# A change to a kernel

A Trainium2 kernel in raw Bass. Each change is traced through the code before it is run; then its result is given, and at the end why.

## The inputs

From the reference program:

~~~python
D_MODEL = 1024
BATCH = 1
SEQ = 512
DEPTH = 2
MLA_HEADS = 4
MLA_Q_LORA = 384
MLA_KV_LORA = 256
MLA_NOPE_DIM = 128
MLA_ROPE_DIM = 64
MLA_V_DIM = 128
MLA_WIDTH = MLA_HEADS * MLA_V_DIM
ROPE_THETA = 10000.0
Q_BLOCK = 128
MLSTM_HEADS = 4
MLSTM_HEAD_DIM = 64
MLSTM_WIDTH = MLSTM_HEADS * MLSTM_HEAD_DIM
MLSTM_CONV = 5
MLSTM_CHUNK = 64
FNET_GROUPS = 4
FNET_GROUP_DIM = 64
FNET_WIDTH = FNET_GROUPS * FNET_GROUP_DIM
MIX_WIDTH = MLA_WIDTH + MLSTM_WIDTH + FNET_WIDTH
IN_SPLITS = (MLA_Q_LORA, MLA_KV_LORA, MLA_ROPE_DIM, MLSTM_WIDTH, MLSTM_WIDTH, MLSTM_WIDTH, 4 * MLSTM_HEADS, FNET_WIDTH)
D_IN = MLA_Q_LORA + MLA_KV_LORA + MLA_ROPE_DIM + 3 * MLSTM_WIDTH + 4 * MLSTM_HEADS + FNET_WIDTH
D_FF = 2816
PLE_DIM = 256
EPS = 1e-6
HEAD_DIM = 64
A_Q_HEADS = 8
A_KV_HEADS = 2
WINDOW = 128
ROPE_DIM = HEAD_DIM // 4
ROPE_THETA_2 = 500000.0
B_HEADS = 4
B_DK = 64
B_DV = 64
C_HEADS = 4
C_DK = 64
C_DV = 64
CONV_WIDTH = 4
CHUNK = 64
C_CONV_CH = C_HEADS * (2 * C_DK + C_DV)
def setup_inputs(seed=0):
    out = dict(first_inputs(seed))
    for name, value in second_inputs(seed + 1).items():
        if name != "x":
            out[name + "_2"] = value
    return out
def setup_inputs(seed=0):
    import zlib
    import numpy as np
    out = dict(_drawn_inputs(seed))
    spreads = {}
    factors = {'ffn1_norm': 4.462,
     'mix_norm': 2.796,
     'mla_q_norm': 8.0,
     'mla_kv_norm': 8.0,
     'mlstm_conv_b': 2.794,
     'mlstm_i_bias': 8.0,
     'mlstm_head_norm': 8.0,
     'mlstm_skip': 8.0,
     'fnet_b': 3.896,
     'ffn2_norm': 5.568,
     'ple_gate_norm': 8.0,
     'ple_post_norm': 4.555,
     'norm_mix_2': 2.685,
     'attn_q_norm_2': 8.0,
     'attn_k_norm_2': 8.0,
     'attn_sinks_2': 200.0,
     'hgrn_out_norm_2': 7.925,
     'gdn_a_log_2': 3.366,
     'gdn_out_norm_2': 7.901,
     'norm_ffn_2': 5.479}
    for name, (base, spread) in spreads.items():
        noise = np.random.default_rng([zlib.crc32(name.encode()), seed]).standard_normal(out[name].shape)
        drawn = base * np.exp(spread * noise) if base else spread * noise
        out[name] = __import__('jax').numpy.asarray(drawn.astype(out[name].dtype))
    for name, factor in factors.items():
        out[name] = (out[name] * factor).astype(out[name].dtype)
    return out
~~~

## The kernel

This version passes the check below. Parts that the changes do not touch are left out, as marked.

~~~python
import math
from contextlib import ExitStack
import numpy as np
import concourse.bass as bass
from concourse import mybir
F32 = mybir.dt.float32
F32R = mybir.dt.float32r
I32 = mybir.dt.int32
ALU = mybir.AluOpType
ACT = mybir.ActivationFunctionType
AX = mybir.AxisListType
P = 128
S = 512
ST = S // P
# ... lines 15 to 19 left out
HD = 64
# ... lines 21 to 85 left out
def pack(columns):
    where, at = {}, 0
# ... lines 88 to 93 left out
    for names in (BLOCK1, BLOCK2):
        at = common
# ... lines 96 to 100 left out
    for name, a in columns.items():
        dst, base = (second, common) if name in BLOCK2 else (first, 0)
        at = where[name][0] - base
# ... lines 104 to 110 left out
def columns_of(table):
    at, out = 0, {}
# ... lines 113 to 120 left out
def program(nc, t, where, ctx):
    def sb(name, shape, dt=F32):
        return ctx.enter_context(nc.sbuf_tensor(name, shape, dt))
# ... lines 124 to 143 left out
    ps = [ctx.enter_context(nc.psum_tensor(f"ps{i}", [P, S], F32)) for i in range(8)]
    V, A, T, G = nc.vector, nc.scalar, nc.tensor, nc.gpsimd
# ... lines 146 to 160 left out
    class Stage:
        last = None
        count = 0
# ... lines 164 to 167 left out
        def sem(self, name):
            if name not in self.sems:
                self.sems[name] = self.held.enter_context(nc.semaphore(f"{name}_{Stage.count}"))
            return self.sems[name]
# ... lines 172 to 194 left out
    class Order:
        def __init__(self, eng, sem):
            self.eng, self.sem, self.count = eng, sem, 0
# ... lines 198 to 201 left out
        def done(self, ins):
            self.tick(ins)
            self.eng.wait_ge(self.sem, self.count)
# ... lines 205 to 219 left out
    def C(name, rows=None, a=0, b=None):
        at, width, r = where[name]
# ... lines 222 to 228 left out
    def col(l, table, name, k=0, rows=P):
        at, width = table[name]
# ... lines 231 to 238 left out
    def split_products(bank, lhs_hi, lhs_lo, rhs_hi, rhs_lo, kt, before=None, first=True, last=True):
# ... lines 240 to 247 left out
        def __init__(self, name, at, kt=DT):
            self.hi = aliased(name + "_hi", [P, kt, S], at)
            self.lo = aliased(name + "_lo", [P, kt, S], at + kt * S)
    class Ring:
        def __init__(self, items):
# ... lines 253 to 256 left out
            self.high_done, self.low_done, self.used = [ctx.enter_context(nc.semaphore(s)) for s in
# ... lines 258 to 266 left out
        def clear(self, sp):
            for sem in self.landed + [self.high_done, self.low_done, self.used]:
# ... lines 269 to 279 left out
        def high(self, act, n):
# ... lines 281 to 286 left out
            if n >= HL:
                act.wait_ge(self.used, n - HL + 1)
            A.activation(self.hi[:, n % HL, 0:size], raw[:, n % RAW, 0:size], ACT.Copy).then_inc(self.high_done, 1)
# ... lines 290 to 355 left out
    class Emit:
# ... lines 357 to 359 left out
        def act(self, act, k):
            if self.dst:
                A.activation(self.dst.hi[:, k, :], h[:, k, :], ACT.Copy, scale=self.gains[k]).then_inc(self.high, 1)
# ... lines 363 to 383 left out
    class ShiftEmit(Emit):
        def __init__(self, st, tag, gains, shifts, dst, whole):
            super().__init__(st, tag, gains, dst)
            self.shifts, self.whole = shifts, whole
            self.sums, self.rooted, self.scaled = [st.sem(tag + n) for n in ("_sums", "_rooted", "_scaled")]
# ... lines 389 to 395 left out
        def pe(self, pe):
            self.summed(pe)
            T.matmul(ps[6][:, :], ones(P), hsq[:, :], start=True, stop=True).then_inc(self.sums, 1)
        def act_finish(self, act):
            act.wait_ge(self.sums, 1)
            A.activation(root, ps[6][:, :], ACT.Sqrt, scale=1.0 / D, bias=self.bias()).then_inc(self.rooted, 1)
            for k in range(DT):
                act.wait_ge(self.scaled, k + 1)
                A.activation(self.dst.hi[:, k, :], self.whole[:, k, :], ACT.Copy).then_inc(self.high, 1)
# ... lines 405 to 414 left out
    class Rstd:
        def __init__(self, st, tag, source):
            self.source = source
            self.shifted = isinstance(source, ShiftEmit)
            self.sums, self.rooted, self.inverted = [st.sem(tag + n) for n in ("_sums", "_rooted", "_inverted")]
        def pe(self, pe, consts=None):
            if consts:
                pe.wait_ge(consts, 16)
            if not self.shifted:
                self.source.summed(pe)
                T.matmul(ps[6][:, :], ones(P), hsq[:, :], start=True, stop=True).then_inc(self.sums, 1)
        def act(self, act):
            if not self.shifted:
                act.wait_ge(self.sums, 1)
                A.activation(root, ps[6][:, :], ACT.Sqrt, scale=1.0 / D, bias=C("eps")).then_inc(self.rooted, 1)
        def dve(self, dve):
            if not self.shifted:
                dve.wait_ge(self.rooted, 1)
            V.reciprocal(R[:, :], root).then_inc(self.inverted, 1)
            dve.wait_ge(self.inverted, 1)
    class Norm:
        def __init__(self, st, name, src, dst, gains, width, space, bank, lhs=None):
# ... lines 437 to 448 left out
            self.inverted = st.sem(name + "_inverted")
# ... lines 450 to 480 left out
        def invert(self, dve):
            dve.wait_ge(self.rooted, 1)
            V.reciprocal(self.rstd, self.root).then_inc(self.inverted, 1)
        def dve_finish(self, dve):
            dve.wait_ge(self.inverted, 1)
# ... lines 486 to 521 left out
    class Tables:
# ... lines 523 to 528 left out
        def act_condition(self, act):
            at = cg["cond"][0]
            A.activation(parg[:, at:at + DT], parg[:, at:at + DT], ACT.Silu).then_inc(self.cond_ready, 1)
# ... lines 532 to 584 left out
    class Adaptive:
        def __init__(self, st, l, half):
            self.l, self.half = l, half
            self.landed, self.scaled, self.added, self.used, self.summed = [
                st.sem(f"a{l}{half}_{n}") for n in ("landed", "scaled", "added", "used", "summed")]
        def sp(self, sp, n):
            if n:
                sp.wait_ge(self.used, n)
            sp.dma_start(aw.rearrange("p a n -> p (a n)"), t["ada"][self.l, n + NADA * self.half, :, :]).then_inc(self.landed, 16)
        def pool(self, pool):
            for n in range(NADA):
# ... lines 596 to 610 left out
                pool.sem_inc(self.used, 1)
# ... lines 612 to 619 left out
    class Embed:
        def __init__(self, st, l):
            self.l = l
            self.done, self.copied, self.squares, self.added = [st.sem("e_" + n) for n in ("done", "copied", "squares", "added")]
            self.sums, self.rooted, self.inverted = [st.sem("e_" + n) for n in ("sums", "rooted", "inverted")]
        def pe(self, pe, n):
            ring.ready(pe, n)
            for j in range(DT):
# ... lines 628 to 633 left out
                split_products(ps[4 + j % 2][:, :], w_(ring.hi), w_(ring.lo), p_[0], p_[1], 2) \
                    .then_inc(self.done if j < DT - 1 else ring.used, 1 if j < DT - 1 else 3)
        def pe_sum(self, pe):
            pe.wait_ge(self.added, DT)
            T.matmul(ps[7][:, :], ones(P), e_sum, start=True, stop=True).then_inc(self.sums, 1)
        def act(self, act, n):
            for j in range(DT):
                if j < DT - 1:
                    act.wait_ge(self.done, j + 1)
                else:
                    act.wait_ge(ring.used, n + 3)
                A.activation(e_at[:, j, :], ps[4 + j % 2][:, :], ACT.Copy).then_inc(self.copied, 1)
# ... lines 646 to 649 left out
        def act_root(self, act):
            act.wait_ge(self.sums, 1)
            A.activation(e_rstd, ps[7][:, :], ACT.Sqrt, scale=1.0 / D, bias=C("eps")).then_inc(self.rooted, 1)
# ... lines 653 to 660 left out
        def dve_invert(self, dve):
            dve.wait_ge(self.rooted, 1)
            V.reciprocal(e_rstd, e_rstd).then_inc(self.inverted, 1)
            dve.wait_ge(self.inverted, 1)
# ... lines 665 to 667 left out
    class FeedForward:
        def __init__(self, st, tag, x, hid, source, emit, scales, adaptive=None, embed=None, tables=None, consts=None, store=False):
# ... lines 670 to 689 left out
        def pe(self, pe):
            n = self.n0
            for c, (t0, nt) in enumerate(CHUNKS):
                for j in range(t0, t0 + nt):
                    for a in range(2):
# ... lines 695 to 697 left out
                        split_products(ps[2 * (j % 2) + a][:, :], ring.tile(ring.hi, n), ring.tile(ring.lo, n),
                                       lambda k: self.x.hi[:, k, :], lambda k: self.x.lo[:, k, :], DT,
                                       self.source.tile_wait(pe) if n == self.n0 else None).then_inc(ring.used, 1)
# ... lines 701 to 708 left out
                for o in range(DT):
# ... lines 710 to 714 left out
                    split_products(ps[4 + o % 2][:, :], ring.tile(ring.hi, n), ring.tile(ring.lo, n),
                                   lambda k: self.hid.hi[:, k, :], lambda k: self.hid.lo[:, k, :], nt,
                                   (lambda k: pe.wait_ge(self.hid_ready, t0 + k + 1)) if o == 0 else None).then_inc(ring.used, 1)
# ... lines 718 to 755 left out
        def dve(self, dve):
            n = self.n0
            for c, (t0, nt) in enumerate(CHUNKS):
                for j in range(t0, t0 + nt):
# ... lines 760 to 762 left out
                    dve.wait_ge(ring.used, n + 1)
# ... lines 764 to 766 left out
                    dve.wait_ge(ring.used, n + 2)
# ... lines 768 to 790 left out
                for o in range(DT):
                    dve.wait_ge(ring.used, n + 1)
# ... lines 793 to 856 left out
    class ProjectOut:
        AHEAD = 4
        BANKS = (4, 5, 2, 3, 4, 5, 4, 5)
        def __init__(self, st, emit, late, gates=None):
# ... lines 861 to 875 left out
        def pe(self, pe):
# ... lines 877 to 882 left out
            for j in range(self.AHEAD):
                self.part(pe, j, self.late.tiles, False, True).then_inc(ring.used, 1)
            for j in range(self.AHEAD, DT):
                ring.ready(pe, self.n0 + j)
                pe.wait_ge(self.h_updated, j - 3 if j < 6 else j - 1)
                self.part(pe, j, self.order, True, True).then_inc(ring.used, 1)
            if isinstance(self.emit, ShiftEmit):
                self.emit.pe(pe)
        def act_high(self, act, i):
            A.activation(ys.hi[:, self.order[i], :], yv[:, self.order[i], :], ACT.Copy).then_inc(self.high, 1)
# ... lines 893 to 918 left out
        def dve(self, dve):
# ... lines 920 to 931 left out
            for j in range(DT):
                dve.wait_ge(ring.used, self.n0 + j + 1)
# ... lines 934 to 940 left out
    class GateEmbed:
# ... lines 942 to 949 left out
        def pe(self, pe):
            for j in range(DT):
# ... lines 952 to 957 left out
                split_products(ps[4 + j % 2][:, :], ring.tile(ring.hi, n), ring.tile(ring.lo, n),
                               lambda k: self.x.hi[:, k, :], lambda k: self.x.lo[:, k, :], DT,
                               self.source.tile_wait(pe) if j == 0 else None).then_inc(ring.used, 1)
# ... lines 961 to 975 left out
        def dve(self, dve):
            for j in range(DT):
# ... lines 978 to 980 left out
                dve.wait_ge(ring.used, self.n0 + j + 1)
# ... lines 982 to 991 left out
    class FinalShift(ShiftEmit):
# ... lines 993 to 1005 left out
        def act(self, act, k):
            if k == 0:
                act.wait_ge(self.weights, 2)
            A.activation(sq[:, k % 2, :], h[:, k, :], ACT.Square, scale=final_w[:, k:k + 1]).then_inc(self.squares, 1)
# ... lines 1010 to 1014 left out
    class FinalNorm:
# ... lines 1016 to 1018 left out
        def act(self, act, j):
# ... lines 1020 to 1026 left out
            if j == 9:
                act.wait_ge(self.summed, 1)
                A.activation(rope_tmp, ps[5][:, :], ACT.Sqrt, scale=1.0 / D, bias=C("eps")).then_inc(self.rooted, 1)
        def dve(self, dve, j):
# ... lines 1031 to 1038 left out
            if j == 10:
                dve.wait_ge(self.rooted, 1)
                V.reciprocal(rope_tmp, rope_tmp).then_inc(self.inverted, 1)
# ... lines 1042 to 1045 left out
        def pool(self, pool):
            pool.wait_ge(self.inverted, 1)
# ... lines 1048 to 1063 left out
    class Project:
# ... lines 1065 to 1071 left out
        def pe(self, pe):
            for j in range(self.count):
# ... lines 1074 to 1077 left out
                split_products(ps[j % 4][:, :], ring.tile(ring.hi, n), ring.tile(ring.lo, n),
                               lambda k: self.x.hi[:, k, :], lambda k: self.x.lo[:, k, :], DT,
                               self.source.tile_wait(pe) if j == 0 else None).then_inc(ring.used, 1)
# ... lines 1081 to 1089 left out
            for i in range(4):
# ... lines 1091 to 1097 left out
                mm.then_inc(ring.used, 1)
# ... lines 1099 to 1108 left out
        def dve_rows(self, dve):
            dve.wait_ge(self.row_rooted, 1)
            V.reciprocal(rowsum[:, 1, :], rowsum[:, 0, :]).then_inc(self.rows_inverted, 1)
        def act_rows(self, act, parts):
            act.wait_ge(self.rows_inverted, 1)
            act.wait_ge(ring.used, self.n0 + self.count + 4)
# ... lines 1115 to 1117 left out
        def dve_finish(self, dve, parts):
            dve.wait_ge(self.rows_inverted, 1)
            dve.wait_ge(ring.used, self.n0 + self.count + 4)
# ... lines 1121 to 1123 left out
    class Project1(Project):
        def __init__(self, st, l, m, x, source, space):
# ... lines 1126 to 1132 left out
            vz = m[8]
# ... lines 1134 to 1137 left out
        def sp(self, sp):
            y, cq, ckv, kr, mx, mo, gi, gf, vz, uq, ukv = self.m
# ... lines 1140 to 1154 left out
        def act(self, act):
            y, cq, ckv, kr, mx, mo, gi, gf, vz, uq, ukv = self.m
# ... lines 1157 to 1176 left out
        def dve(self, dve):
            y, cq, ckv, kr, mx, mo, gi, gf, vz, uq, ukv = self.m
            dst = [cq[:, 0, :], cq[:, 1, :], cq[:, 2, :], ckv[:, 0, :], ckv[:, 1, :], mx[:, 0, 2:2 + S], mx[:, 1, 2:2 + S],
                   mo[:, 0, :], mo[:, 1, :], kr, kr_tmp]
            for j in range(self.count):
# ... lines 1182 to 1188 left out
                dve.wait_ge(ring.used, self.n0 + j + 1)
# ... lines 1190 to 1207 left out
    def mixer1_buffers():
# ... lines 1209 to 1212 left out
        vz = m.get(ST, 640)
# ... lines 1214 to 1236 left out
    def mixer1_attention(l, m, work):
        y, cq, ckv, kr, mx, mo, gi, gf, vz, uq, ukv = m
# ... lines 1239 to 1249 left out
        with Stage() as st:
            done, copied = st.sem("done"), st.sem("copied")
            turned, rotated = st.sem("turned"), st.sem("rotated")
            scores_ready, negmax_ready, exp_ready = st.sem("scores_ready"), st.sem("negmax_ready"), st.sem("exp_ready")
            probs_ready, pT_ready, pT_copied = st.sem("probs_ready"), st.sem("pT_ready"), st.sem("pT_copied")
# ... lines 1255 to 1262 left out
            def _(pe):
                for j in range(14):
                    if j >= 4:
                        pe.wait_ge(copied, j - 3)
                    bank = ps[j % 4][:, :]
# ... lines 1268 to 1288 left out
                for m in range(N + 3):
# ... lines 1290 to 1298 left out
                    if 2 <= m < N + 2:
                        g = m - 2
                        pe.wait_ge(probs_ready, g + 1)
# ... lines 1302 to 1316 left out
            def _(act):
                for j in range(14):
                    if j == 2:
                        act.wait_ge(gate_in, 1)
                        A.activation(soft[0:36, :], absf[0:36, :], ACT.Exp, scale=-1.0).then_inc(gate_out, 1)
                        act.wait_ge(gate_out, 1)
                        A.activation(soft[0:36, :], soft[0:36, :], ACT.Ln, bias=C("one", 36)).then_inc(gate_out, 1)
                    if j == 10:
                        act.wait_ge(gate_in, 2)
                        A.activation(M[0:36, :], M[0:36, :], ACT.Exp, scale=-1.0).then_inc(gate_out, 1)
# ... lines 1327 to 1333 left out
                    A.activation(dst, ps[j % 4][:, :], ACT.Copy).then_inc(copied, 1)
# ... lines 1335 to 1340 left out
                for m in range(N):
# ... lines 1342 to 1346 left out
                    if m % ST == 3 and m >= ST:
                        hd = m // ST - 1
                        act.wait_ge(y_ready, hd + 1)
                        A.activation(y[:, hd, :], ps[4 + hd % 2][:, :], ACT.Copy).then_inc(y_copied, 1)
                act.wait_ge(y_ready, H)
                A.activation(y[:, H - 1, :], ps[4 + (H - 1) % 2][:, :], ACT.Copy).then_inc(y_copied, 1)
            @st.block.vector
            def _(dve):
# ... lines 1355 to 1375 left out
                for m, (dst, src) in enumerate(((rows_a, a), (rows_m, F), (rows_t, M))):
# ... lines 1377 to 1385 left out
                for m in range(N + 3):
# ... lines 1387 to 1398 left out
                    if 1 <= m <= N:
                        g = m - 1
                        dve.wait_ge(exp_ready, g + 1)
                        order.done(V.reciprocal(inv[:, g:g + 1], total[:, g:g + 1]))
                        V.tensor_scalar(prob[:, g % 3, :], prob[:, g % 3, :], inv[:, g:g + 1], None, ALU.mult) \
                         .then_inc(probs_ready, 1)
    def mixer1_mlstm(l, m, work, spectrum):
        part, spec, second, dft, fw = spectrum
        y, cq, ckv, kr, mx, mo, gi, gf, vz, uq, ukv = m
        sp_ = work.copy()
        conv, xc, qk, ws, absf, soft, lf, F, a, M, rows_a, rows_m, rows_t, acol = mlstm_buffers(sp_)
        qks = sp_.get(2, 2, ST, S)
        wgt = sp_.get(4, S)
        thr, larger = conv, absf
        dens, nums = [sp_.get(S), second[:, 0, :]], [sp_.get(S), second[:, 1, :]]
        hsum = sp_.get(2, S)
        groups = [(p, d, e) for p in range(2) for d in range(2) for e in range(2)]
        steps = [(g, j) for g in range(8) for j in (range(ST) if groups[g][1] == 0 else range(ST - 1, -1, -1))]
        NP = 4
        PIECE = S // 4
        sums = lambda q, e: ps[e if q == 2 else 5 + e]
        def head(a_, p, e, cols):
            return qk[64 * e:64 * e + 64, a_, p, cols]
        def span(g, j):
            return slice(j * P, S) if groups[g][1] == 0 else slice(0, (j + 1) * P)
        with Stage() as st:
            dft_landed, dft_done, dft_copied = st.sem("dft_landed"), st.sem("dft_done"), st.sem("dft_copied")
            evacuated = st.sem("evacuated")
            qk_done, qk_copied = st.sem("qk_done"), st.sem("qk_copied")
            m_spread, arg_ready, exp_ready = st.sem("m_spread"), st.sem("arg_ready"), st.sem("exp_ready")
            weighted, wgt_ready = st.sem("weighted"), st.sem("wgt_ready")
            used, t_spread, thr_ready, dir_ready = st.sem("used"), st.sem("t_spread"), st.sem("thr_ready"), st.sem("dir_ready")
            bounded, inverted = st.sem("bounded"), st.sem("inverted")
# ... lines 1432 to 1435 left out
            def fourier(pe, j, k):
                bank = ps[4][:, :]
# ... lines 1438 to 1444 left out
                if j < 4:
                    mm = T.matmul(bank, vz[:, k, 384 + c * P:384 + (c + 1) * P], dft[:, j % 2, k, :], start=(k == 0), stop=(k == last))
                elif j < 6:
                    mm = T.matmul(bank, C("dft_s") if k else C("dft_c"), part[:, c, k, :], start=(k == 0), stop=(k == last))
                else:
                    mm = T.matmul(bank, fw[:, c, :], spec[:, c, :], start=True, stop=True)
                if k == last:
                    mm.then_inc(dft_done, 1)
            def fourier_copy(act, j):
                act.wait_ge(dft_done, j + 1)
                if j < 6:
                    ins = A.activation(part[:, j // 2, j % 2, :] if j < 4 else spec[:, j - 4, :], ps[4][:, :], ACT.Copy)
# ... lines 1457 to 1459 left out
            def scores(pe, m):
# ... lines 1461 to 1463 left out
                T.matmul(ps[m % 2][:, :], head(1, p, hh, slice(jj * P, (jj + 1) * P)), head(0, p, hh, slice(0, S)),
                         start=True, stop=True).then_inc(qk_done, 1)
            def scores_copy(act, m):
                act.wait_ge(qk_done, m + 1)
                A.activation(qks[:, m // 8, m % 2, m // 2 % ST, :], ps[m % 2][:, :], ACT.Copy).then_inc(qk_copied, 1)
            def spread(pe, g):
                p, d, e = groups[g]
# ... lines 1471 to 1475 left out
            def _(pe):
# ... lines 1477 to 1480 left out
                for s_, (g, j) in enumerate(steps):
                    p, d, e = groups[g]
                    q, k = g // 2, s_ % ST
                    if s_ < 2:
                        scores(pe, 4 + 2 * s_)
                        scores(pe, 5 + 2 * s_)
# ... lines 1487 to 1497 left out
                    else:
# ... lines 1499 to 1501 left out
                        if e == 0:
                            if q:
                                pe.wait_ge(thr_ready, q)
                            T.matmul(ps[7][:, :], pick_pair(36, 5 * d + p), rows_t[0:36, :], start=True, stop=True).then_inc(t_spread, 1)
                    if k == 0:
                        if q == 2:
                            pe.wait_ge(qk_copied, 16)
                        elif q:
                            pe.wait_ge(evacuated, e + 1 if q == 1 else e + 3)
# ... lines 1511 to 1518 stand in the diff
                    act.wait_ge(dir_ready, q - 1)
                top, bottom = slice(0, HD), slice(HD, P)
# ... lines 1521 to 1526 stand in the diff
                    scores_copy(act, m)
                for s_, (g, j) in enumerate(steps):
                    p, d, e = groups[g]
                    q, k = g // 2, s_ % ST
                    act.wait_ge(arg_ready, s_ + 1)
                    A.activation(wgt[:, s_ % 4, span(g, j)], wgt[:, s_ % 4, span(g, j)], ACT.Exp).then_inc(exp_ready, 1)
                    if s_ < 2:
                        scores_copy(act, 4 + 2 * s_)
                        scores_copy(act, 5 + 2 * s_)
                    if k < 2 and 1 <= g <= 4:
                        scores_copy(act, 6 + 2 * g + k)
                    if k == 0 and e == 1:
                        act.wait_ge(t_spread, q + 1)
                        if q >= 2:
                            act.wait_ge(dir_ready, q - 1)
# ... lines 1542 to 1552 stand in the diff
                order.done(V.scalar_tensor_tensor(out=larger, in0=dens[q % 2], scalar=-1.0, in1=thr[:, q % 2, :],
                                                  op0=ALU.mult, op1=ALU.max))
                V.tensor_tensor(dens[q % 2], dens[q % 2], larger, ALU.max).then_inc(bounded, 1)
                dve.wait_ge(bounded, q + 1)
            def invert(dve, q, cols):
                V.reciprocal(dens[q % 2][:, cols], dens[q % 2][:, cols]).then_inc(inverted, 1)
            @st.block.vector
            def _(dve):
                order = Order(dve, st.sem("dve_order"))
                for s_ in range(len(steps) + 1):
                    if s_ < len(steps):
                        g, j = steps[s_]
                        p, d, e = groups[g]
                        r = span(g, j)
                        if s_ % ST == 0:
                            dve.wait_ge(m_spread, g + 1)
                        if s_ >= 4:
                            dve.wait_ge(used, s_ - 3)
                        rc = 32 * d + 2 * p + e
                        V.tensor_scalar(wgt[:, s_ % 4, r], ps[2 + g % 2][:, r], acol[:, j, rc:rc + 1], 0.0, ALU.add, ALU.min) \
                         .then_inc(arg_ready, 1)
                    if s_ >= 1:
                        g, j = steps[s_ - 1]
                        p, d, e = groups[g]
                        r = span(g, j)
                        dve.wait_ge(exp_ready, s_)
                        dve.wait_ge(qk_copied, 8 * p + 2 * j + e + 1)
                        wx = wgt[:, (s_ - 1) % 4, :]
                        V.tensor_tensor(wx[:, r], wx[:, r], qks[:, p, e, j, r], ALU.mult).then_inc(weighted, 1)
                    q, i = divmod(s_, 2 * ST)
                    if 1 <= q < NP and i == 2:
                        bound(dve, order, q - 1)
# ... lines 1585 to 1596 stand in the diff
                for s_, (g, j) in enumerate(steps):
                    d = groups[g][1]
                    wx = wgt[:, s_ % 4, j * P:(j + 1) * P]
                    pool.wait_ge(weighted, s_ + 1)
                    G.tensor_tensor(wx, wx, C("upto") if d == 0 else C("from"), ALU.mult).then_inc(wgt_ready, 1)
                    q, i = divmod(s_, 2 * ST)
                    if q and i == 2 * ST - 1:
                        q -= 1
                        p, d = divmod(q, 2)
                        pool.wait_ge(inverted, 4 * q + 4)
                        if d == 0:
                            G.tensor_tensor(hsum[:, p, :], nums[q % 2], dens[q % 2], ALU.mult).then_inc(dir_ready, 1)
                        else:
                            order.done(G.tensor_tensor(nums[q % 2], nums[q % 2], dens[q % 2], ALU.mult))
                            pool.wait_ge(dir_ready, q)
                            G.tensor_tensor(hsum[:, p, :], hsum[:, p, :], nums[q % 2], ALU.add).then_inc(dir_ready, 1)
        return hsum, xc, mo
# ... lines 1614 to 1625 left out
    w_top, w_nmax, w_total, w_esink, w_inv = [slack.get(8, ST) for _ in range(5)]
# ... lines 1627 to 1639 left out
    NL = len(LEVELS)
    class HeadNorms:
        def __init__(self, st, tag, x, gains, width, space=None, bank=ps[6]):
# ... lines 1643 to 1660 left out
        def dve_invert(self, dve, cols=slice(0, S)):
            dve.wait_ge(self.rooted, 1)
            V.reciprocal(self.rstd[self.rows, cols], self.root[self.rows, cols]).then_inc(self.inverted, 1)
        def pe_spread(self, pe, r, bank, pieces=1):
            pe.wait_ge(self.inverted, pieces)
# ... lines 1666 to 1671 left out
    class Project2(Project):
        def __init__(self, st, l, x, source, final=None):
# ... lines 1674 to 1745 left out
        def act_after(self, act, j):
# ... lines 1747 to 1757 left out
            if j == 8:
                act.wait_ge(self.g_in, 1)
                A.activation(head_root[R4, :], head_root[R4, :], ACT.Exp, scale=-1.0).then_inc(self.g_out, 1)
# ... lines 1761 to 1765 left out
            if j == 10:
# ... lines 1767 to 1769 left out
                A.activation(dcols.rearrange("p j c -> p (j c)"), ps[7][:, 0:ST * 68], ACT.Copy).then_inc(self.cols_ready, 1)
# ... lines 1771 to 1782 left out
            if j == 13:
                act.wait_ge(self.l2.inverted, 1)
                self.win.act_root(act)
            if j == 14:
                act.wait_ge(self.f_in, 1)
                A.activation(flat(taps), flat(taps), ACT.Exp, scale=-1.0).then_inc(self.f_out, 1)
                act.wait_ge(self.f_out, 1)
                A.activation(flat(taps), flat(taps), ACT.Ln, bias=C("one")).then_inc(self.f_out, 1)
            if j == 20:
# ... lines 1792 to 1795 left out
                A.activation(flat(bf), flat(bf), ACT.Sigmoid, scale=-1.0).then_inc(self.f_out, 1)
# ... lines 1797 to 1881 left out
        def dve(self, dve):
            for j in range(self.count):
# ... lines 1884 to 1889 left out
                dve.wait_ge(ring.used, self.n0 + j + 1)
# ... lines 1891 to 1914 left out
    def mixer2(l):
# ... lines 1916 to 1922 left out
        sc = [ytop.get(ST, 2 * P), ytop.get(ST, 2 * P), last_sc]
# ... lines 1924 to 1935 left out
        state = flat(kb)[:, 0:2 * HD].rearrange("p (a c) -> p a c", c=HD)
        vnew = flat(kb)[:, 2 * HD:6 * HD].rearrange("p (a c) -> p a c", c=HD)
        o = gm
        pairs_ = [(j, f) for j in range(4) for f in range(2)]
        steps = [(v, c) for v in range(NL) for c in range(2)]
        turns = [(v, hd) for v in range(NL) for hd in range(H)]
        NS = len(turns)
        sk = c2["sinks"][0]
        def halves(a, c, L):
            v = a[:, c, :].rearrange("p (b a k) -> p b a k", a=2, k=L)
            return v[:, :, 0, :], v[:, :, 1, :]
        def headcols(i):
            return ecol[:, :, 4 * i:4 * i + 4].unsqueeze(3).to_broadcast([P, ST, H, HD])
# ... lines 1949 to 1955 stand in the diff
            own_done, own_copied = st.sem("own_done"), st.sem("own_copied")
            lev_done, lev_copied = st.sem("lev_done"), st.sem("lev_copied")
            tail_in, tail_exp, tail_ready = st.sem("tail_in"), st.sem("tail_exp"), st.sem("tail_ready")
            off_done, off_copied, o_done, o_copied = st.sem("off_done"), st.sem("off_copied"), st.sem("o_done"), st.sem("o_copied")
            hg_gate = st.sem("hg_gate")
            hg_norm = HeadNorms(st, "hg", [hg[:, c, :] for c in range(2)], [col(l, c2, "hgrn_norm")] * 2, HD,
                                Space(REST_AT, 4 * S), ps[2])
# ... lines 1963 to 1974 left out
            def window_pe(pe):
                for m in range(11):
                    g = m - 2
                    if m < 8:
                        j, f = pairs_[m]
                        b = 64 * f
                        if m:
                            pe.wait_ge(masked, 2 * m)
# ... lines 1983 to 1986 left out
                    def turn(half):
                        for q in (2 * half, 2 * half + 1):
                            for a in range(2):
                                mm = T.transpose(ps[2][:, (q % 2) * 256 + a * P:(q % 2) * 256 + (a + 1) * P],
                                                 sc[g % 3][:, q, a * P:(a + 1) * P], C("ident"))
                        mm.then_inc(pT_ready, 1)
                    if 0 <= g < 8:
                        pe.wait_ge(probs_ready, ST * (g + 1))
# ... lines 1995 to 1997 left out
                    if m >= 3:
# ... lines 1999 to 2004 left out
                        for q in range(ST):
                            for a in range(0 if q else 1, 2):
                                mm = T.matmul(ps[3][b:b + 64, q * P:(q + 1) * P], vn[:, q - 1 + a, f * HD:(f + 1) * HD],
# ... lines 2008 to 2014 left out
            def window_act(act):
                for m in range(11):
                    g = m - 2
                    def copy(half):
                        act.wait_ge(pT_ready, 2 * g + half + 1)
                        A.activation(pT[g % 2][half], ps[2][:, :], ACT.Copy).then_inc(pT_copied, 1)
                    if 0 <= g < 8:
                        if g >= 2:
                            act.wait_ge(y_ready, g - 1)
                        copy(0)
                    if m < 8:
                        act.wait_ge(negmax_ready, m + 1)
                        for q in range(ST):
                            A.activation(sc[m % 3][:, q, :], sc[m % 3][:, q, :], ACT.Exp, bias=w_nmax[:, m, q:q + 1],
# ... lines 2029 to 2034 stand in the diff
                        act.wait_ge(y_ready, n + 1)
                        A.activation(yv[64 * f:64 * f + 64, j, :], ps[3][64 * f:64 * f + 64, :], ACT.Copy).then_inc(y_copied, 1)
                    if 0 <= g < 8:
                        copy(1)
                    yield
            def window_dve(dve):
                order = order_a
                for m in range(11):
                    if m < 8:
# ... lines 2044 to 2046 left out
                        for a in range(2):
                            mask = C("window").rearrange("p (q k) -> p q k", q=2) if a == 0 else \
                                C("window", None, 256, 512).unsqueeze(1).to_broadcast([P, 2, 2 * P])
                            V.scalar_tensor_tensor(out=sc[m % 3][:, 2 * a:2 * a + 2, :],
                                                   in0=ps[a][:, :].rearrange("p (q k) -> p q k", q=2),
                                                   scalar=HD ** -0.5, in1=mask, op0=ALU.mult, op1=ALU.add).then_inc(masked, 1)
                        dve.wait_ge(masked, 2 * m + 2)
                        order.done(V.reduce_max(w_top[:, m, :], sc[m % 3][:, :, :], AX.X))
                        V.tensor_scalar(w_nmax[:, m, :], w_top[:, m, :], par2[:, l, sk + m:sk + m + 1], -1.0, ALU.max, ALU.mult) \
                         .then_inc(negmax_ready, 1)
                    if 1 <= m < 9:
# ... lines 2058 to 2067 stand in the diff
                pe.wait_ge(pT_copied, 16)
                pe.wait_ge(y_copied, 8)
                for c in range(2):
                    for j in range(ST):
                        q = slice(j * P, (j + 1) * P)
                        for e, r in enumerate(heads_of):
                            mm = T.matmul(ps[2 * c + e][:, q], kk[r, c, q], bq[r, c, q], start=True, stop=True)
                            if j == ST - 1:
                                mm.then_inc(own_done, 1)
                yield
                for i in range(len(steps) + 3):
                    g = i - 2
                    if 0 <= g < len(steps):
# ... lines 2081 to 2084 left out
                        for j in range(ST):
                            q = slice(j * P, (j + 1) * P)
                            for e, r in enumerate(heads_of):
# ... lines 2088 to 2092 left out
                for c in range(2):
# ... lines 2094 to 2097 left out
                    for e, r in enumerate(heads_of):
                        T.matmul(ps[2 * e][:, 0:P], kd[r, c, 0:P], qd[r, c, P:2 * P], start=True, stop=True)
                    for e, r in enumerate(heads_of):
                        T.matmul(ps[2 * e][:, P:2 * P], kd[r, c, 2 * P:3 * P], qd[r, c, 3 * P:S], start=True, stop=True)
                    for e, r in enumerate(heads_of):
                        T.matmul(ps[2 * e][:, 2 * P:3 * P], far[r, c, 0, :], qd[r, c, 2 * P:3 * P], start=True, stop=True)
                    for e, r in enumerate(heads_of):
                        T.matmul(ps[2 * e][:, 3 * P:S], far[r, c, 0, :], far[r, c, 1, :], start=True, stop=True)
                    for e, r in enumerate(heads_of):
                        T.matmul(ps[2 * e + 1][:, 0:P], kd[r, c, P:2 * P], qd[r, c, 2 * P:3 * P], start=True, stop=True)
                    for e, r in enumerate(heads_of):
# ... lines 2109 to 2134 left out
            def hgrn_act(act):
# ... lines 2136 to 2146 left out
                for c in range(2):
                    for e in range(2):
# ... lines 2149 to 2151 left out
                        A.activation(off[:, hd, 0:512], ps[2 * e][:, :], ACT.Copy).then_inc(off_copied, 1)
                        A.activation(off[:, hd, 512:768], ps[2 * e + 1][:, 0:256], ACT.Copy).then_inc(off_copied, 1)
                    yield
                for c in range(2):
                    act.wait_ge(o_done, c + 1)
                    A.activation(hg[:, c, :], ps[c][:, :], ACT.Copy).then_inc(o_copied, 1)
# ... lines 2158 to 2349 left out
            def delta_act(act):
                for j in range(4):
                    act.wait_ge(nat_done, j + 1)
                    A.activation((kN if j < 2 else vN)[:, 2 * (j % 2):2 * (j % 2) + 2, :].rearrange("p a c -> p (a c)"),
                                 ps[4 + j][:, :], ACT.Copy).then_inc(nat_copied, 1)
# ... lines 2355 to 2364 left out
                for i in range(NS + 1):
                    g = i - 2
                    if g >= H and turns[g][0] < NL - 1:
                        act.wait_ge(tt_done, g - H + 1)
                        A.activation(Tn[:, turns[g][1], :, :].rearrange("p j k -> p (j k)"), ps[7][:, :], ACT.Copy).then_inc(n_updated, 1)
# ... lines 2370 to 2377 left out
                for a in range(2):
                    A.activation(U[:, 2 * a:2 * a + 2, :].rearrange("p a c -> p (a c)"), ps[4 + a][:, :], ACT.Copy).then_inc(u_copied, 1)
                act.wait_ge(w_done, 1)
                for c in range(2):
                    A.activation(WT[:, c, :], ps[6 + c][:, :], ACT.Copy).then_inc(w_copied, 1)
# ... lines 2383 to 2390 left out
            def delta_dve(dve):
# ... lines 2392 to 2436 left out
                for j in range(ST):
# ... lines 2438 to 2448 left out
                    for c in range(2):
                        V.scalar_tensor_tensor(out=state[:, c, :], in0=state[:, c, :], scalar=eGB[:, c, (j + 1) * P - 1:(j + 1) * P],
                                               in1=ps[6][:, c * HD:(c + 1) * HD], op0=ALU.mult, op1=ALU.add).then_inc(s_ready, 1)
# ... lines 2452 to 2516 left out
    with Stage() as st:
# ... lines 2518 to 2537 left out
        def _(pool):
            pool.wait_ge(ring.used, ffn2.n0)
            turn2.pool(pool)
            pool.wait_ge(ring.used, ffn1.n0)
# ... lines 2542 to 2565 left out
    with Stage() as st:
# ... lines 2567 to 2575 left out
        order = Order(V, st.sem("modulation_order"))
# ... lines 2577 to 2586 left out
        def _(pool):
            pool.wait_ge(ring.used, ffn2.n0)
# ... lines 2589 to 2653 left out
def tiles(w, cols=None):
# ... lines 2655 to 2659 left out
    L, n, _, K = a.shape
# ... lines 2661 to 2718 left out
    order = [0, 4, 1, 5, 2, 6, 3, 7]
# ... lines 2720 to 2756 left out
~~~

## The check

Each version is built for the chip and then run in the instruction-level simulator with its race detector on. The run must end, and the outputs must be finite and agree with the reference within bounds. A version can fail by a data race, a semaphore race, a deadlock, NaN or inf, wrong values, a read of memory that it has not written, or a refusal by the build. The simulator fills memory that was never written with NaN and refuses most reads of bytes that still belong to an earlier tile.

## Change 1, to the kernel above

~~~diff
--- before.py
+++ after.py
@@ -1511,8 +1511,14 @@
                     pe.wait_ge(wgt_ready, s_ + 1)
                     r = span(g, j)
                     at = 3 * HD * p + HD * e
-                    T.matmul(sums(q, e)[:, r], vz[:, j, at:at + P], wgt[:, s_ % 4, r], start=(k == 0), stop=(k == ST - 1)) \
-                     .then_inc(used, 1)
+                    if g == len(groups) - 1:
+                        done = slice(j * P, (j + 1) * P)
+                        for i in range(ST - 1, j - 1, -1):
+                            mm = T.matmul(sums(q, e)[:, done], vz[:, i, at:at + P], wgt[:, ST - 1 - i, done],
+                                          start=(i == ST - 1), stop=(i == j))
+                    else:
+                        mm = T.matmul(sums(q, e)[:, r], vz[:, j, at:at + P], wgt[:, s_ % 4, r], start=(k == 0), stop=(k == ST - 1))
+                    mm.then_inc(used, 1)
             def evacuate(act, q, e):
                 act.wait_ge(used, 8 * q + ST * (e + 1))
                 if e == 0 and q >= 2:
@@ -1521,6 +1527,13 @@
                 dst, of = (top, (top, bottom)) if e == 0 else (bottom, (bottom, top))
                 A.activation(nums[q % 2][dst, :], sums(q, e)[of[0], :], ACT.Copy)
                 A.activation(dens[q % 2][dst, :], sums(q, e)[of[1], :], ACT.Copy).then_inc(evacuated, 1)
+            last_pieces = [(slice(3 * P, S), 29), (slice(2 * P, 3 * P), 30), (slice(0, 2 * P), 32)]
+            def evacuate_last(act, i):
+                q = NP - 1
+                cols, count = last_pieces[i]
+                act.wait_ge(used, count)
+                A.activation(nums[q % 2][HD:P, cols], sums(q, 1)[HD:P, cols], ACT.Copy)
+                A.activation(dens[q % 2][HD:P, cols], sums(q, 1)[0:HD, cols], ACT.Copy).then_inc(evacuated, 1)
             @st.block.scalar
             def _(act):
                 for m in range(4):
@@ -1542,11 +1555,14 @@
                         A.activation(thr[:, q % 2, :], ps[7][:, :], ACT.Copy).then_inc(thr_ready, 1)
                     if k == 1 and e == 0 and q:
                         evacuate(act, q - 1, 1)
-                    if k == 2 and e == 1:
+                    if k == (2 if q < NP - 1 else 1) and e == 1:
                         evacuate(act, q, 0)
                     if k == 3:
                         fourier_copy(act, g)
-                evacuate(act, NP - 1, 1)
+                    if s_ == len(steps) - 1:
+                        evacuate_last(act, 0)
+                for i in range(1, len(last_pieces)):
+                    evacuate_last(act, i)
             def bound(dve, order, q):
                 dve.wait_ge(evacuated, 2 * q + 2)
                 dve.wait_ge(thr_ready, q + 1)
@@ -1585,12 +1601,19 @@
                     if 1 <= q < NP and 3 <= i <= 6:
                         invert(dve, q - 1, slice((i - 3) * PIECE, (i - 2) * PIECE))
                 q = NP - 1
-                bound(dve, order, q)
-                invert(dve, q, slice(0, S))
-                dve.wait_ge(inverted, 4 * q + 1)
-                order.done(V.tensor_tensor(nums[q % 2], nums[q % 2], dens[q % 2], ALU.mult))
-                dve.wait_ge(dir_ready, q)
-                V.tensor_tensor(hsum[:, 1, :], hsum[:, 1, :], nums[q % 2], ALU.add)
+                for i, (cols, _) in enumerate(last_pieces):
+                    den, num, most = dens[q % 2][:, cols], nums[q % 2][:, cols], larger[:, cols]
+                    dve.wait_ge(evacuated, 2 * q + 2 + i)
+                    dve.wait_ge(thr_ready, q + 1)
+                    order.done(V.scalar_tensor_tensor(out=most, in0=den, scalar=-1.0, in1=thr[:, q % 2, cols],
+                                                      op0=ALU.mult, op1=ALU.max))
+                    V.tensor_tensor(den, den, most, ALU.max).then_inc(bounded, 1)
+                    dve.wait_ge(bounded, q + 1 + i)
+                    V.reciprocal(den, den).then_inc(inverted, 1)
+                    dve.wait_ge(inverted, 4 * q + 1 + i)
+                    order.done(V.tensor_tensor(num, num, den, ALU.mult))
+                    dve.wait_ge(dir_ready, q)
+                    V.tensor_tensor(hsum[:, 1, cols], hsum[:, 1, cols], num, ALU.add)
             @st.block.gpsimd
             def _(pool):
                 order = Order(pool, st.sem("pool_order"))
@@ -1949,7 +1972,7 @@
         hv = lambda a: a.rearrange("p j (e c) -> p j e c", c=HD)
         with Stage() as st:
             scores_ready, negmax_ready, exp_ready = st.sem("scores_ready"), st.sem("negmax_ready"), st.sem("exp_ready")
-            masked, probs_ready = st.sem("masked"), st.sem("probs_ready")
+            masked, probs_ready, inv_ready = st.sem("masked"), st.sem("probs_ready"), st.sem("inv_ready")
             pT_ready, pT_copied, y_ready, y_copied = (st.sem("pT_ready"), st.sem("pT_copied"), st.sem("y_ready"),
                                                       st.sem("y_copied"))
             diff_ready, decay_ready, x_ready = st.sem("diff_ready"), st.sem("decay_ready"), st.sem("x_ready")
@@ -2029,6 +2052,11 @@
                                          accum_out=w_total[:, m, q:q + 1])
                         A.activation(w_esink[:, m, :], w_nmax[:, m, :], ACT.Exp, bias=par2[:, l, sk + m:sk + m + 1]) \
                          .then_inc(exp_ready, 1)
+                    if 1 <= m < 9:
+                        act.wait_ge(inv_ready, m)
+                        for q in range(ST):
+                            A.activation(sc[(m - 1) % 3][:, q, :], sc[(m - 1) % 3][:, q, :], ACT.Copy,
+                                         scale=w_inv[:, m - 1, q:q + 1]).then_inc(probs_ready, 1)
                     if m >= 3:
                         n = m - 3
                         j, f = pairs_[n]
@@ -2058,10 +2086,7 @@
                         g = m - 1
                         dve.wait_ge(exp_ready, m)
                         order.done(V.tensor_tensor(w_inv[:, g, :], w_total[:, g, :], w_esink[:, g, :], ALU.add))
-                        order.done(V.reciprocal(w_inv[:, g, :], w_inv[:, g, :]))
-                        for q in range(ST):
-                            V.tensor_scalar(sc[g % 3][:, q, :], sc[g % 3][:, q, :], w_inv[:, g, q:q + 1], None, ALU.mult) \
-                             .then_inc(probs_ready, 1)
+                        V.reciprocal(w_inv[:, g, :], w_inv[:, g, :]).then_inc(inv_ready, 1)
                     yield
             def hgrn_pe(pe):
                 pe.wait_ge(masked, 16)
~~~

### Trace

1. Hunks in order.
 - mLSTM PE: for g = 7, the span matmul is replaced by one accumulation per column block into `sums(3,1)`, which is ps[6]. It reads `wgt` slots `ST-1-i` and still makes one `used` increment per step.
 - `evacuate_last` and `last_pieces` are added: ACT copies of ps[6] in three column pieces, incrementing `evacuated`.
 - ACT loop: `evacuate(act, 3, 0)` moves from k = 2 to k = 1. Piece 0 follows the work of s_ = 31, and pieces 1 and 2 follow the loop.
 - DVE tail: bound, reciprocal, multiply and add are done per piece, with waits on `evacuated`, `bounded` and `inverted`.
 - Window attention: `inv_ready` is added, and the scaling of `sc` by `w_inv` moves from DVE to ACT.

2. Do the new matmuls compute the same sums? Group 7 is (p,d,e) = (1,1,1), so j runs 3,2,1,0 at s_ = 28..31 in slots 0,1,2,3. Row i therefore sits in slot 3-i, as written.
 - At j=3, i=3 only: columns 384:512, slot 0.
 - At j=1, i=3,2,1: columns 128:256, slots 0,1,2. Each of those slots was filled over `slice(0,(i+1)*P)`, which includes these columns.
 - At j=0, i=3..0: columns 0:128, with the last row from slot 3.
 `pe.wait_ge(wgt_ready, s_ + 1)` covers the newest slot, and earlier steps covered the older ones.

3. Does the repeated `start` damage finished columns? The Trainium skill's PSUM page says that a first matmul clears written-bits over the whole bank but leaves the data. Each block group runs to its stop before the next starts, and no finished block accumulates again. The values survive.

4. Could DVE refill a slot too early? The last refill, at s_ = 31, waits `used >= 28`, and that slot was read by step 27. No step 32 overwrites slots 0..3. `used` still ends at 32.

5. The moved evacuation at s_ = 29 waits `used >= 24+4 = 28`, which is step 27. That step needs exponentials that ACT issued earlier. `dir_ready >= 2` is raised by Pool at its step 23, after `inverted >= 8`, which DVE reaches at s_ = 22. No cycle forms.

6. Tail counts. `evacuated` is 6 after q = 2, 7 after `evacuate(3,0)`, then 8, 9, 10; DVE waits 8, 9, 10. `bounded` was 3 and the pieces wait 4, 5, 6. `inverted` was 12 and the pieces wait 13, 14, 15; Pool's largest wait on it is 12. `dir_ready` reaches 3 through Pool at s_ = 31, which DVE awaits as `q` = 3. Each dependent DVE pair has `order.done` or a semaphore wait between its members. Column slices of `larger`, `dens[1]` and `nums[1]` are disjoint between pieces, so ACT filling a later piece does not touch the one DVE works on.

7. Partition mapping: the old e = 1 call copied bottom to bottom for `nums` and top to bottom for `dens`. The new lines copy `[HD:P]` to `[HD:P]` and `[0:HD]` to `[HD:P]`, which is the same. Piece thresholds: 29 means j=3 is finished (384:512), 30 means j=2 (256:384), 32 means j=0 (0:256). Byte ranges read are complete.

8. Question: may ACT read ps[6] after `used >= 29` or `>= 30` while PE still has steps to write there? The old `evacuate(act, NP - 1, 1)` waited `8*3 + 4*2 = 32`, so the bank was idle when it was read. The new piece 0 waits only 29, so steps 29, 30 and 31 of PE remain unordered with it. Piece 1 waits 30, so steps 30 and 31 remain unordered with it. PE's step 31 waits `wgt_ready >= 32`, which depends on the exponential of step 31 through DVE and Pool, not on any `evacuated` value that the pieces raise.

 After that exponential, ACT runs `fourier_copy(act, 7)` and piece 0, while DVE and Pool prepare step 31 and PE issues four matmuls into ps[6][:, 0:128]. These accesses can coincide. ACT reads partitions 64..127, then 0..63; PE writes all 128 partitions of the same bank. Every quadrant is therefore shared.

 Columns are disjoint, but the Trainium skill's PSUM page says that a TensorE write and a ScalarE read of one bank and quadrant collide even at different addresses, and that hardware does not arbitrate. The printed lines contain no wait that closes this.

9. Window ACT: at m=1, ACT waits `inv_ready >= 1`. DVE reaches it at its m=1 after `exp_ready >= 1`, raised at ACT's m=0. At m=4, DVE needs ACT's exponential of tile 3 and PE's scores for tile 4. At m=8, DVE needs `exp_ready >= 8`. DVE's second half never waits on ACT's same turn, so there is no cycle within the window. The driver interleaving the generators is left out.

10. Window data: ACT re-reads `sc[(m-1)%3]` after its own exponential through `exp_ready`, DVE, then `inv_ready`, so the read after write is ordered. DVE finishes `w_inv` before that increment. `probs_ready` still gains four per tile, matching `ST * (g + 1)`. DVE's overwrite at m=3 of `sc[0]` follows PE's transposes of tile 0, issued at PE's m=2 before the scores for tile 3. A [P,1] `scale` is a legal ACT operand, like the [P,1] `scale=final_w[:, k:k + 1]` that `FinalShift.act` passes. No fault is found here.

11. Weighing: arithmetic, counts and window handoff hold. The unsafe place is the partial evacuation of ps[6]: bytes are disjoint, but bank and quadrants are shared with matmuls that nothing orders against the reads. The forecast is a PSUM bank conflict reported as a data race. What remains uncertain is whether the detector judges PSUM by bank or by bytes; by bytes alone the version would pass.

Verdict before the run: it fails with a data race (chance of passing: 36 in 100).

### Result

The version failed with a data race.

~~~text
PsumBankConflict: PSUM bank conflict (core 0): Activation READ(ps6) and the earlier PE WRITE(ps6) both use PSUM bank 6, partitions 64-95, and nothing orders them: the earlier instruction is PE instruction #2214 and engine Activation is only synchronized with PE instructions through #2212.
Prior Instruction I-4543 :  PE Matmult out=[dt.float32@ps6_set+256:[[512, 128], [1, 128]]] in=[dt.float32@arena_49_set+35480:[[39450, 128], [1, 128]], dt.float32@arena_49_set+14856:[[39450, 128], [1, 128]]] start_tensor_calc=False stop_tensor_calc=True tile_size=(128, 128) tile_position=(0, 0)  update:S[used_3]++1
Current Instruction I-4701 : ACT Activation wait:S[used_3]>=29 out=[dt.float32@arena_49_set+2536960:[[39450, 64], [1, 128]]] in=[dt.float32@ps6_set+33152:[[512, 64], [1, 128]], 0, 1, 0] func=ActivationFunctionType.Copy 
~~~

## Trying a fix

Step 8 found this. Activation I-4701 waits `used_3` >= 29, so it knows PE only through #2212, step 28. Its source, ps6_set+33152, is ps[6] from partition 64, columns 384:512. PE #2214, I-4543, writes columns 256:384 at step 29. Early pieces need banks PE has finished with.

~~~diff
--- before.py
+++ after.py
@@ -1418,4 +1418,5 @@
         PIECE = S // 4
         sums = lambda q, e: ps[e if q == 2 else 5 + e]
+        last_sums = [ps[6], ps[6], ps[1], ps[0]]
         def head(a_, p, e, cols):
             return qk[64 * e:64 * e + 64, a_, p, cols]
@@ -1513,7 +1514,9 @@
                     at = 3 * HD * p + HD * e
                     if g == len(groups) - 1:
+                        if k == 0:
+                            pe.wait_ge(evacuated, 6)
                         done = slice(j * P, (j + 1) * P)
                         for i in range(ST - 1, j - 1, -1):
-                            mm = T.matmul(sums(q, e)[:, done], vz[:, i, at:at + P], wgt[:, ST - 1 - i, done],
+                            mm = T.matmul(last_sums[j][:, done], vz[:, i, at:at + P], wgt[:, ST - 1 - i, done],
                                           start=(i == ST - 1), stop=(i == j))
                     else:
@@ -1533,6 +1536,7 @@
                 cols, count = last_pieces[i]
                 act.wait_ge(used, count)
-                A.activation(nums[q % 2][HD:P, cols], sums(q, 1)[HD:P, cols], ACT.Copy)
-                A.activation(dens[q % 2][HD:P, cols], sums(q, 1)[0:HD, cols], ACT.Copy).then_inc(evacuated, 1)
+                bank = last_sums[cols.start // P]
+                A.activation(nums[q % 2][HD:P, cols], bank[HD:P, cols], ACT.Copy)
+                A.activation(dens[q % 2][HD:P, cols], bank[0:HD, cols], ACT.Copy).then_inc(evacuated, 1)
             @st.block.scalar
             def _(act):
~~~

Each early piece now has its own bank: ps[0] is finished at `used` 29 and ps[1] at 30, while ps[6] is read only at 32. The new wait for `evacuated` 6 covers both earlier reads of `sums(2, e)`; ACT reaches it at step 25 needing only `used` 24, so no cycle forms. All counts stay. The risk left is an unprinted use of ps[0] or ps[1], or a fault hidden in the window handoff. Chance of passing: 85 in 100.

The patched version passed the check.

The run confirms that ps[0] and ps[1] hold the early pieces without a conflict; the patched version was not run on a chip. The patch cures the fault and keeps the piecewise tail. It gives up only the sharing of one bank: `pe.wait_ge(evacuated, 6)` is met at ACT's step 25, before the exponential that step 28 needs anyway. The printed lines show no other place to mend. The window hunks passed too, but were not tested alone.

## Why change 1 failed

The rule is on the Trainium skill's PSUM page: accesses by two engines must be kept apart by bank and quadrant, not by address. Before the change, `evacuate(act, NP - 1, 1)` waited `used` >= 32, after the last matmul into the bank, so the bank was idle when it was read. On a chip the skill page gives a collision error and wrong data if the accesses overlap; not run.

The trace in hindsight. The forecast was right. Step 8 decided it: `used >= 29` leaves the PE's steps 29, 30 and 31 unordered with piece 0. Its worked overlap follows step 31, while the message names step 29's block, which the same step had listed.

The result settles step 11's doubt: the detector judges by bank and partitions, since the columns were disjoint. Piece 1 against steps 30 and 31 is the same fault; the patched version reads ps[1] there, clear of the writes to ps[6].

The patched version keeps the window handoff of steps 9 and 10 and the counts of step 6, so the check found no fault in them. Step 10's tile reuse rests partly on left-out score lines, and step 9 leaves out the driver.

To carry over. When one evacuation of a PSUM bank is split into pieces released by earlier counts, check whether matmuls still to come write the same bank and quadrants, even in other columns, with no wait that puts them after the read; and if pieces move to other banks, check the wait that frees those banks.
